# A change to a kernel

A Trainium2 kernel in raw Bass. Each change is traced through the code before it is run; then its result is given, and at the end why.

## The inputs

From the reference program:

~~~python
D_MODEL = 1024
BATCH = 1
SEQ = 1024
DEPTH = 1
N_MIXERS = 3
RMS_EPS = 1e-6
BLOCK = 128
NEG = -1e30
SWA_HEAD_DIM = 64
SWA_HEADS = D_MODEL // SWA_HEAD_DIM
SWA_KV_HEADS = SWA_HEADS // 8
SWA_GROUP = SWA_HEADS // SWA_KV_HEADS
WINDOW = 128
SB_HEAD_DIM = 64
SB_HEADS = D_MODEL // SB_HEAD_DIM
RET_QK_DIM = 256
RET_HEADS = D_MODEL // RET_QK_DIM
RET_V_DIM = 2 * RET_QK_DIM
D_FF = 4 * D_MODEL
N_A = len(range(0, DEPTH, N_MIXERS))
N_B = len(range(1, DEPTH, N_MIXERS))
N_C = len(range(2, DEPTH, N_MIXERS))
DEPTH_2 = 2
GRID_W = 64
CTX_LEN = 256
EPS = 1e-6
A_WIDTH = D_MODEL // 2
A_CONV_W = 31
B_GROUPS = 4
B_WIDTH = D_MODEL // 2
B_GROUP_DIM = B_WIDTH // B_GROUPS
C_WIDTH = D_MODEL // 2
C_CONV_W = 3
HEAD_DIM = 64
N_Q_HEADS = (D_MODEL // 2) // HEAD_DIM
N_KV_HEADS = max(N_Q_HEADS // 4, 1)
Q_GROUP = N_Q_HEADS // N_KV_HEADS
ATT_WIDTH = N_Q_HEADS * HEAD_DIM
KV_WIDTH = N_KV_HEADS * HEAD_DIM
ROPE_BASE = 10000.0
NEG_INF = -1e30
EVEN_MIX = A_WIDTH + B_WIDTH
def setup_inputs(seed=0):
    out = dict(first_inputs(seed))
    for name, value in second_inputs(seed + 1).items():
        if name != "x":
            out[name + "_2"] = value
    return out
def setup_inputs(seed=0):
    import zlib
    import numpy as np
    out = dict(_drawn_inputs(seed))
    spreads = {}
    factors = {'attn_norm': 5.591,
     'mlp_norm': 3.002,
     'final_norm': 2.846,
     'swa_sinks': 10.853,
     'ctx_2': 45.437,
     'c_ctx_2': 2.942,
     'e_norm_2': 8.0,
     'e_b_mod_2': 5.342,
     'e_a_conv_b_2': 8.0,
     'e_a_ln_g_2': 8.0,
     'e_a_ln_b_2': 8.0,
     'e_a_pw_b_2': 8.0,
     'o_norm_2': 7.615,
     'o_b_mod_2': 3.609,
     'o_sink_2': 8.0,
     'final_norm_2': 24.672}
    for name, (base, spread) in spreads.items():
        noise = np.random.default_rng([zlib.crc32(name.encode()), seed]).standard_normal(out[name].shape)
        drawn = base * np.exp(spread * noise) if base else spread * noise
        out[name] = __import__('jax').numpy.asarray(drawn.astype(out[name].dtype))
    for name, factor in factors.items():
        out[name] = (out[name] * factor).astype(out[name].dtype)
    return out
~~~

## The kernel

This version passes the check below. Parts that the changes do not touch are left out, as marked.

~~~python
from contextlib import ExitStack
import concourse.bass as bass
from concourse import mybir
ALU = mybir.AluOpType
ACT = mybir.ActivationFunctionType
F32 = mybir.dt.float32
F32R = mybir.dt.float32r
BF16 = mybir.dt.bfloat16
P = 128
D = 1024
KC = D // P
SEQ = 1024
CTX = 256
TOK = SEQ + CTX
TN = 512
NB = SEQ // P
HALF = 4
TAPS = 31
CG_FACTOR = 4.0
PAD = TAPS // 2
CONV_IN = PAD + SEQ + PAD + CTX + PAD
CONV_OUT = SEQ + PAD + CTX
# ... lines 23 to 31 left out
PARAMS = [("attn_norm", 8), ("mlp_norm", 8), ("final_norm", 8), ("e_norm", 8), ("o_norm", 8),
          ("final_norm2", 8), ("b_mod", 48), ("conv_w", HALF * TAPS), ("conv_b", 4), ("ln_g", 4),
# ... lines 34 to 42 left out
KB = 1024
# ... lines 44 to 46 left out
A_R = A_WHL + 16 * KB
# ... lines 48 to 59 left out
def build(nc, t):
    es = ExitStack()
    def sb(name, shape, at, dtype=F32):
        n = 4 if dtype != BF16 else 2
        for s in shape:
            n *= s
        assert at + n <= A_END, (name, at, n)
        return nc.alloc_sbuf_tensor_at(name, [P, *shape], dtype, offset=at)
    def sem(name):
        return es.enter_context(nc.semaphore(name))
    with es:
# ... lines 71 to 93 left out
        raw_loaded = [sem(f"raw_loaded{i}") for i in range(R)]
        weights_hi = sem("weights_hi")
        weights_split = sem("weights_split")
        units_begun = sem("units_begun")
# ... lines 98 to 141 left out
        norm_sems = {v: sem("norm_" + v) for v in NORM_STEPS}
        norm_counts = dict.fromkeys(NORM_STEPS, 0)
        SQ_SLOTS, V_SLOTS = 3, 4
        squares_done, squares_added, squares_count = sem("squares_done"), sem("squares_added"), [0]
        class Squares:
# ... lines 147 to 159 left out
            def dve(self, dve, j, slot, ti, n):
                dve.wait_ge(squares_done, j + (self.squared0 + 1))
                dve.wait_ge(squares_added, j + (self.added0 + self.FREE))
                dve.tensor_tensor(self.acc[:, ti, 0:n], self.acc[:, ti, 0:n], self.sq[:, slot, 0:n], ALU.add)\
                    .then_inc(squares_added, 1)
        class Norm:
# ... lines 166 to 317 left out
            def low(self, eng, j, signal):
# ... lines 319 to 322 left out
                if self.shift and not self.pool_low(j):
                    eng.scalar_tensor_tensor(L, v, self.shift(c, ti), H, ALU.add, ALU.subtract).then_inc(signal, 1)
# ... lines 325 to 396 left out
        def run_jobs(pe, base, jobs, tiles, rhs, bank_of, done, drained, norm=None, paired=0, between=None, ready=None,
# ... lines 398 to 400 left out
            steps = [(j, k) for k in range(KC) for j in range(paired)]
            steps += [(j, k) for j in range(paired, len(jobs)) for k in range(KC)]
            opened = set()
            for j, k in steps:
# ... lines 405 to 412 left out
                if norm and (ti, k) not in opened:
                    opened.add((ti, k))
# ... lines 415 to 433 left out
        def pcol(name, c):
            return par[:, PC[name] + c:PC[name] + c + 1]
# ... lines 436 to 452 left out
        bias_loaded = sem("bias_loaded")
        par_loaded, vz1_zero = sem("par_loaded"), sem("vz1_zero")
        x_loaded = [sem(f"x_loaded{i}") for i in range(4)]
        x_squares = Squares("x_squares", TILES1, A_R + 96 * KB)
        norm1 = Norm("norm1", lambda c, ti: h[:, c, TN * ti:TN * ti + TN], TILES1,
                     lambda c, ti: pcol("attn_norm", c), None,
# ... lines 459 to 461 left out
        consts_set, qkv_done, qkv_hi, qkv_drained = (sem("consts_set"), sem("qkv_done"), sem("qkv_hi"),
                                                      sem("qkv_drained"))
# ... lines 464 to 521 left out
        def qkv_dve(dve):
# ... lines 523 to 562 left out
            for at, n, scale in ((0, 4, 8.0), (4, 4, 8.0 * CG_FACTOR), (8, 4, 8.0), (12, 4, 8.0 * CG_FACTOR), (16, 8, 8.0)):
                dve.tensor_scalar(sink8[:, at:at + n], par[:, PC["sinks"] + at:PC["sinks"] + at + n], scale, None, ALU.mult)
# ... lines 565 to 579 left out
        def mixed_attention(name, steps, X, pairs, t_tiles, chunks, heads, W, QH, QL, KH, KL, vzH, vzL, in1, sink_of, logits,
# ... lines 581 to 584 left out
            (s_done, s_free, t_done, p_hi, p_lo, pv_done, o_hi, neg_ready, exp_done,
             den_ready, rden_ready, normed0, normed1, v_done, v_hi, v_lo, step1) = (
                sem(f"{name}_{x}") for x in (
                    "s_done s_free t_done p_hi p_lo pv_done o_hi neg_ready exp_done "
                    "den_ready rden_ready normed0 normed1 v_done v_hi v_lo step1").split())
            o_lo = out_lows or sem(name + "_o_lo")
            vz_zero = zeroed or sem(name + "_vz_zero")
            gated, shifted, added = (sem(name + "_" + v) for v in ("gated", "shifted", "added")) if gate else (None,) * 3
            N, nslots = len(steps), len(pT)
            heads_all = 8 if chain_max else 16
            tidx = [0]
            for st in steps:
                tidx.append(tidx[-1] + len(t_tiles(st)))
            NP = len(pairs(steps[0]))
            bulk_pe, bulk_act, bulk_dve, bulk_sp, bulk_urgent = bulk
            plan = []
            for k in range(N + 2):
                for x in range(X):
# ... lines 603 to 606 left out
                    if k >= 2:
                        slot.turns = [(k - 2, y) for y in (2 * x, 2 * x + 1) if y < len(t_tiles(steps[k - 2]))]
# ... lines 609 to 620 left out
            def finished(i):
                tiles = weighed(i)
                return tiles[-1][0] if tiles and tiles[-1][1] == len(t_tiles(steps[tiles[-1][0]])) - 1 else None
# ... lines 624 to 634 left out
            def o_bank(k):
                c0, nc_ = chunks(steps[k])
# ... lines 637 to 639 left out
            def o_dst(a, k):
                c0, nc_ = chunks(steps[k])
                return a[:, c0:c0 + nc_, steps[k][0] * P:steps[k][0] * P + P]
# ... lines 643 to 645 left out
            def att_sp(sp):
                fill = Filler(bulk_sp(sp))
                def gate_load(k):
                    if k >= 2:
                        sp.wait_ge(gated, k - 1)
                    sp.dma_start(gate["tile"](k % 2), gate["source"](steps[k])).then_inc(gate["loaded"][k % 2], 16)
# ... lines 652 to 661 left out
            def att_pe(pe):
# ... lines 663 to 669 left out
                def scores(k, p):
                    g = 2 * (k * NP + p)
                    if q_ready and p == 0:
                        q_ready(pe, steps[k])
                    if g + 2 > S_RING:
                        pe.wait_ge(s_free, g + 2 - S_RING)
                    n = steps[k][0]
                    q = slice(n * P, n * P + P)
                    for halves in zip(*pairs(steps[k])[p]):
# ... lines 679 to 687 left out
                def turn(k, x):
                    g = tidx[k] + x
                    vb, off, hss, mults = t_tiles(steps[k])[x]
# ... lines 691 to 702 left out
                def weigh(k, x):
                    g = tidx[k] + x
                    vb, off, hss, mults = t_tiles(steps[k])[x]
# ... lines 706 to 711 left out
                    for y, (kv, c0, c1) in enumerate(mults):
                        f = slice(64 * kv, 64 * kv + P)
                        if gate:
                            pe.matmul(o_half(k, kv), (vzH, vzL)[kv][:, vb, 64 * (1 - kv):64 * (1 - kv) + P], tH[:, c0:c1],
                                      start=x == 0 and y == 0, stop=False)
                            m = pe.matmul(o_half(k, kv), (vzH, vzL)[kv][:, vb, f], tL[:, c0:c1], start=False,
                                          stop=x == len(t_tiles(steps[k])) - 1 and y == len(mults) - 1)
                            continue
                        _, m = mm3(pe, o_bank(k), vzH[:, vb, f], vzL[:, vb, f], tH[:, c0:c1], tL[:, c0:c1],
                                   x == 0 and y == 0, x == len(t_tiles(steps[k])) - 1 and y == len(mults) - 1)
# ... lines 722 to 736 left out
            def att_dve(dve):
# ... lines 738 to 750 left out
                def logit(k, p):
                    for y, tile in enumerate(pairs(steps[k])[p]):
# ... lines 753 to 756 left out
                        for hs, kv, c, col, w, off, boff in tile:
# ... lines 758 to 763 left out
                            m = dve.tensor_tensor_reduce(
                                out=logits[:, k % 3, hs, off:off + w], in0=banks[:, g % S_RING, boff:boff + w],
                                in1=in1(head, off, w, steps[k]), scale=1.0, scalar=init, op0=ALU.add, op1=ALU.max,
# ... lines 767 to 773 left out
                def neg_max(k):
                    c0, nc_ = chunks(steps[k])
                    s0 = PC["o_sink"] if chain_max else PC["sinks"]
                    dve.wait_ge(s_free, 2 * NP * (k + 1))
                    dve.tensor_scalar(stat[:, NEG, k % 3, 0:heads], stat[:, mx, k % 3, 0:heads], -0.125 / factor(steps[k]), None, ALU.mult)\
# ... lines 779 to 781 left out
                    dve.tensor_tensor(stat[:, ES, k % 3, 0:heads].rearrange("p (c v) -> p c v", v=2),
                                      stat[:, NEG, k % 3, 0:heads].rearrange("p (c v) -> p c v", v=2), sk, ALU.add)\
                        .then_inc(neg_ready, 1)
                def denominators(k):
                    total = stat[:, SUM, k % 3, 0:heads]
                    dve.wait_ge(exp_done, k + 1)
                    dve.tensor_tensor(total, total, stat[:, ES, k % 3, 0:heads], ALU.add).then_inc(den_ready, 1)
# ... lines 789 to 791 left out
                    lo, hi = ranges(steps[k])
# ... lines 793 to 796 left out
                def gate_out(k):
# ... lines 798 to 804 left out
                    for kv in range(2):
                        mine = slice(64 * kv, 64 * kv + 64)
                        m = dve.tensor_tensor(gate["tmp"][mine], o_half(k, kv)[mine].rearrange("p (c q) -> p c q", q=P),
                                              gate["other"][mine], ALU.add)
# ... lines 809 to 835 left out
            def att_act(act):
# ... lines 837 to 866 left out
                def exponentials(k, which):
# ... lines 868 to 870 left out
                    lo, hi = ranges(steps[k])
                    for hs in which:
                        src = logits[:, k % 3, hs, lo:hi]
                        m = act.activation(src, src, ACT.Exp, bias=stat[:, NEG, k % 3, hs:hs + 1], scale=0.125 / factor(steps[k]),
# ... lines 875 to 892 left out
            def att_pool(pool):
# ... lines 894 to 896 left out
                def divide(k):
                    pool.wait_ge(rden_ready, k + 1)
                    lo, hi = ranges(steps[k])
# ... lines 900 to 909 left out
        x_again, wo_done, wo_drained, swa_o_lo = sem("x_again"), sem("wo_done"), sem("wo_drained"), sem("swa_o_lo")
# ... lines 911 to 962 left out
        def heads_act(act):
            for c in range(4):
                for ti in range(2):
                    yield (2 * c + ti + 1) * 4
                    act.wait_ge(qkv_done, 12 + 2 * c + ti + 1)
                    act.activation(aH[:, 4 + c, TN * ti:TN * ti + TN], fill_bank(2 * c + ti), ACT.Copy, scale=CG_FACTOR).then_inc(qkv_hi, 1)
# ... lines 969 to 977 left out
        def heads_dve(dve):
            for c in range(4):
                for ti in range(2):
                    yield (2 * c + ti + 1) * 4
                    dve.wait_ge(qkv_hi, 10 + 2 * c + ti + 1)
                    dst = slice(TN * ti, TN * ti + TN)
                    dve.scalar_tensor_tensor(aL[:, 4 + c, dst], fill_bank(2 * c + ti), CG_FACTOR, aH[:, 4 + c, dst].bitcast(F32),
# ... lines 985 to 995 left out
        def residual_dve(dve):
            for j, (v, f, ti) in enumerate(WO_TILES):
# ... lines 998 to 1001 left out
                dst = hm[:, 2 * (v % 4) + f, TN * ti:TN * ti + TN]
                dve.tensor_tensor(dst, fill_bank(8 + j), dst, ALU.add).then_inc(wo_drained, 1)
# ... lines 1004 to 1045 left out
        norm2 = Norm("norm2", lambda c, ti: hm[:, c, TN * ti:TN * ti + TN], TILES1,
                     lambda c, ti: pcol("mlp_norm", c), None,
# ... lines 1048 to 1053 left out
        (cvec_silu, up_done, up_drained, a_hi, a_sq, a_lo, down_done, down_drained, mod_sum) = (
            sem(x) for x in ("cvec_silu up_done up_drained a_hi a_sq a_lo down_done down_drained "
                             "mod_sum").split())
        mlp_squares = Squares("mlp_squares", TILES1, A_R + 48 * KB)
        mod_loaded = [sem(f"mod_loaded{i}") for i in range(MODS)]
# ... lines 1059 to 1107 left out
        def mlp_dve(dve):
# ... lines 1109 to 1124 left out
                        split_lo(dve, base + 2 + 16 * q + 2 * i + s)
                    for m in range(MODS):
                        dve.wait_ge(mod_loaded[m], (q * 4 + i + 1) * 16)
                        n = 12 * q + 3 * i + m
                        for v in range(2):
                            dve.wait_ge(mod_sum, 2 * n + v + 5)
                            dve.scalar_tensor_tensor(
                                mod_junk[:], mod_w[:, m, :], 1.0, cvec[:, v, :], ALU.mult, ALU.mult,
                                accum_out=modv[:, bass.ds(12 * q + 3 * i + m, 1), v:v + 1].rearrange("p a n -> p (a n)"))\
                                .then_inc(mod_sum, 1)
            def down(q, squares=None):
                for i in range(0, 4):
                    for s in range(2):
                        for ti in range(2):
                            j = q * 16 + (2 * i + s) * 2 + ti
                            dve.wait_ge(down_done, j + 1)
                            dst = hm[:, bass.ds(2 * i + s, 1), TN * ti:TN * ti + TN].rearrange("p a n -> p (a n)")
                            dve.tensor_tensor(dst, bank(4 + s * 2 + ti), dst, ALU.add).then_inc(down_drained, 1)
                            if squares:
                                squares.dve(dve, (2 * i + s) * 2 + ti, ti, ti, TN)
                        split_lo(dve, base + 2 + 16 * q + 8 + 2 * i + s)
            for q in range(0, QUARTERS - 1):
                hidden(q)
                down(q)
            hidden(QUARTERS - 1)
            mlp_squares.start(dve)
            down(QUARTERS - 1, mlp_squares)
        def mlp_pe(pe):
            norm2.pe(pe)
            pe.sem_inc(up_drained, 4)
            pe.sem_inc(down_drained, 4)
            def up(q, first):
                for i in range(first, 4):
                    for s in range(2):
                        linear_unit(pe, base + 16 * q + 2 * i + s, q * 16 + (2 * i + s) * 2, KC, TILES1, hl(mH, mL),
                                    lambda ti: s * 2 + ti, up_done, up_drained)
            def down(q):
                for i in range(0, 4):
                    for s in range(2):
                        linear_unit(pe, base + 16 * q + 8 + 2 * i + s, q * 16 + (2 * i + s) * 2, KC, TILES1, hl(aH, aL),
                                    lambda ti: 4 + s * 2 + ti, down_done, down_drained,
                                    lambda pe, ti, k: pe.wait_ge(a_lo, q * 16 + (2 * k + ti + 1 + R_SLOTS)))
            first_pair(pe, base, TILES1, hl(mH, mL), lambda s, ti: s * 2 + ti, up_done, norm2)
            up(0, 1)
            norm2.wait(pe, "rstd_ready", 2)
            down(0)
            for q in range(1, QUARTERS):
                up(q, 0)
                down(q)
        A_X = A_R
        A_U = A_R + 41 * KB
        A_B = A_R + 121 * KB
        A_M = A_R + 161 * KB
        def both(name, chunks, at, dtype=F32):
            a = sb(name, [chunks, SEQ], at, dtype)
            return a, sb(name + "c", [chunks, CTX], at + chunks * SEQ * 4, dtype)
        def tile_of(pair, c, ti):
            return pair[0][:, c, TN * ti:TN * ti + TN] if ti < 2 else pair[1][:, c, :]
        def hl2(pairH, pairL):
            return lambda part, k, c0, n: tile_of(pairL if part else pairH, k, c0 // TN)
        x = (h, sb("xc", [KC, CTX], A_X + 32 * KB))
        u2H, u2L = both("u2H", KC, A_U, F32R), both("u2L", KC, A_U + 40 * KB, F32R)
        xs_d = nc.dram_tensor("x_scratch", (P, KC, SEQ), F32).ap()
        gates_d = nc.dram_tensor("gates_scratch", (KC, P, TOK), F32).ap()
        x2_d = nc.dram_tensor("x2_scratch", (P, KC, SEQ), F32).ap()
        ag_d = nc.dram_tensor("ag_scratch", (P, HALF, SEQ), F32).ap()
        def vec(ti):
            return 1 if ti == 2 else 0
        def mod_norm(name, layer, tmp, x_ready, squares=None):
            return Norm(name, lambda c, ti: tile_of(x, c, ti), TILES2,
                        lambda c, ti: gmod[:, layer, c, vec(ti):vec(ti) + 1],
                        lambda c, ti: modv[:, 24 * layer + c, vec(ti):vec(ti) + 1],
                        lambda part, c, ti: tile_of(u2L if part else u2H, c, ti), tmp, sum_banks=(6, 7, 5), x_ready=x_ready,
                        squares=squares, sum_order=None if squares else [2, 0, 1])
        sig = sb("sig", [TOK], A_M)
        val = sb("val", [TOK], A_M + 5 * KB)
        bt = sb("bt", [TOK], A_M + 10 * KB)
        bf = sb("bf", [SEQ], A_M + 15 * KB)
        conv_in = sb("conv_in", [HALF, CONV_IN], A_X)
        CO_AT = A_X + (HALF * CONV_IN * 4 + 31) // 32 * 32
# ... lines 1205 to 1213 stand in the diff
                     None, None, A_M, out32=lambda c, ti: h[:, c, TN * ti:TN * ti + TN], sum_banks=(0, 1), squares=mlp_squares)
        def x_final(eng, c, ti):
            if ti < 2:
                norm3.wait(eng, "ready", ti * KC + c + 1)
            else:
                eng.wait_ge(ctx_loaded, 16)
        norm4 = mod_norm("norm4", 0, A_B, x_final)
        E0, T3 = W0["ein"], len(TILES2)
        MAIN0, CTX0 = PAD, PAD + SEQ + PAD
        CTX_OUT = SEQ + PAD
        E_FREE = 6
        def ein_sp(sp):
            sp.wait_ge(up_done, QUARTERS * 16)
            sp.dma_start(x[1][:], t["ctx"]).then_inc(ctx_loaded, 16)
            norm3.wait(sp, "ready", 2 * KC)
            sp.dma_start(xs_d, h[:]).then_inc(x_spilled, 16)
            loads(sp, "ein", "ein")
        def ein_act(act):
            act.sem_inc(gate_stored[0], 16)
            act.sem_inc(gate_stored[1], 16)
            norm3.act(act)
            norm4.act(act)
            def drain(i, s, ti, dst, func):
                j = (2 * i + s) * T3 + ti
                act.wait_ge(ein_done, j + 1)
                act.activation(dst, bank(s * T3 + ti, TILES2[ti][1]), func).then_inc(ein_drained, 1)
            for i in range(0, HALF):
                act.wait_ge(ci_ready, i + 1)
                for s, (dst, func) in enumerate(((sig, ACT.Sigmoid), (val, ACT.Copy))):
                    for ti, (c0, n) in enumerate(TILES2):
                        drain(i, s, ti, dst[:, c0:c0 + n], func)
                    split_hi(act, E0 + 2 + 2 * i + s)
            act.wait_ge(ci_ready, HALF + 1)
            def gate(i, s, buf):
                act.wait_ge(gate_stored[s], 16 * i + 16)
                for ti, (c0, n) in enumerate(TILES2):
                    drain(i + 4, s, ti, buf[:, c0:c0 + n], ACT.Silu)
# ... lines 1251 to 1267 stand in the diff
            norm4.pool(pool)
            pool.wait_ge(x_spilled, 16)
# ... lines 1270 to 1275 stand in the diff
                dve.tensor_tensor(modv[:, :, v], modv[:, :, v], par[:, PC["b_mod"]:PC["b_mod"] + 48], ALU.add)\
                    .then_inc(mod_step, 1)
            dve.wait_ge(mod_step, 2)
            for layer, name in enumerate(("e_norm", "o_norm")):
# ... lines 1280 to 1287 stand in the diff
            dve.sem_inc(b_lo, 1)
            def product(c):
                dve.wait_ge(ein_drained, (2 * c + 2) * T3 + E_FREE)
                dve.tensor_tensor(conv_in[:, c, MAIN0:MAIN0 + SEQ], sig[:, 0:SEQ], val[:, 0:SEQ], ALU.mult)
                dve.tensor_tensor(conv_in[:, c, CTX0:CTX0 + CTX], sig[:, SEQ:TOK], val[:, SEQ:TOK], ALU.mult)\
                    .then_inc(ci_ready, 1)
# ... lines 1294 to 1313 stand in the diff
                    tap = steps[c]
                    src = conv_in[:, c, tap:tap + CONV_OUT]
                    dst = conv_out[:, c, :]
                    w = par[:, PC["conv_w"] + c * TAPS + tap:PC["conv_w"] + c * TAPS + tap + 1]
                    if tap == 0:
                        dve.wait_ge(ci_ready, c + 2)
                        dve.tensor_scalar(dst, src, w, pcol("conv_b", c), ALU.mult, ALU.add).then_inc(conv_step, 1)
                    else:
                        dve.wait_ge(conv_step, latest[c] + 1)
                        dve.scalar_tensor_tensor(dst, src, w, dst, ALU.mult, ALU.add).then_inc(conv_step, 1)
                    steps[c], latest[c] = tap + 1, tapped[0]
                    tapped[0] += 1
            for v in range(20):
                if v < 16:
                    if v == 1:
                        dve.wait_ge(consts_set, 4 + 3)
                    if v < 8 and v % 2:
                        product(v // 2)
                    split_lo(dve, E0 + v + 2)
                    taps(7, min((v + 1) // 2, HALF))
                else:
# ... lines 1335 to 1340 stand in the diff
            norm4.pe(pe)
            linear(pe, E0, 20, TILES2, hl2(u2H, u2L), ein_done, ein_drained, norm4)
        LN_SQ = 4
        ZC = 10
        zH = sb("zH", [ZC, D], A_U, F32R)
        zL = sb("zL", [ZC, D], A_U + 40 * KB, F32R)
        sH = sb("sH", [HALF, CONV_OUT], A_X, F32R)
        sL = sb("sL", [HALF, CONV_OUT], CO_AT, F32R)
        sq = sb("ln_sq", [LN_SQ, TN], A_M)
        rs = sb("ln_rs", [TOK], A_M + 8 * KB)
        STILES = [(0, TN), (TN, TN), (CTX_OUT, CTX)]
        (sum_done, centred, ln_sq_ready, ln_sq_used, ln_rms, ln_rstd, ln_v, ln_silu, s_hi, s_lo, z_done, z_hi,
         z_lo) = (sem("ln_" + v) for v in "sum_done centred sq_ready sq_used rms rstd v silu s_hi s_lo z_done z_hi z_lo".split())
        Z_BANKS, MEAN_BANKS = (6, 0), (2, 5, 4)
        jobs = [(ti, c) for ti in range(3) for c in range(HALF)]
        fH = sb("fH", [HALF, TOK], A_B, F32R)
        fL = sb("fL", [HALF, TOK], A_B + 20 * KB, F32R)
        yH, yL = both("yH", KC, A_U, F32R), both("yL", KC, A_U + 40 * KB, F32R)
        gt = sb("gt", [2, TOK], A_M + 19 * KB)
        gv = sb("gv", [3, TN], A_M + 13 * KB)
        (dft_done, f_hi, f_lo, mix_done, mix_v, y_hi, y_lo) = (sem(v) for v in
                                                               "dft_done f_hi f_lo mix_done mix_v y_hi y_lo".split())
        gate_loaded = [sem("gate_loaded0"), sem("gate_loaded1")]
        ODD, MOD2, MOD0 = (6, 7, 2, 0), (4, 5), (1, 3)
        def strided(r, m):
            return lambda f, g: f[:, g, 0:SEQ].rearrange("p (n m) -> p n m", m=m)[:, :, r]
        fjobs = [(ODD[g], 0, 512, g, strided(1, 2), 1.0) for g in range(4)]
        fjobs += [(MOD2[g // 2], 256 * (g % 2), 256, g, strided(2, 4), 1.0) for g in range(4)]
        fjobs += [(MOD0[g // 2], 256 * (g % 2), 256, g, strided(0, 4), 1.0) for g in range(4)]
        fjobs += [(MOD2[g // 2], 256 * (g % 2), 256, g, lambda f, g: f[:, g, SEQ:TOK], 2.0) for g in range(4)]
        mjobs = [(4 + g, 4 + g, None, ti) for g in range(4) for ti in range(3)] + \
                [(f, f, pcol("pw_b", f), ti) for f in range(4) for ti in range(3)]
        def four_sp(sp):
            order = [4, 5, 6, 7, 0, 1, 2, 3]
            for s in range(2):
                sp.wait_ge(gate_stored[s], 16 * 5)
            for i, g in enumerate(order):
                if i == 2:
                    for u in range(W0["dft"] + 2, W0["pw"] + 2):
                        load_unit(sp, u)
                if i == 6:
                    load_unit(sp, W0["eout"])
                if i == 7:
                    load_unit(sp, W0["eout"] + 1)
                if i >= 2:
                    sp.wait_ge(mix_v, 3 * (i - 1))
# ... lines 1387 to 1393 stand in the diff
                    m = pe.matmul(bank(MEAN_BANKS[ti], n), ones[:], conv_out[:, c, c0:c0 + n], start=c == 0, stop=c == HALF - 1)
                m.then_inc(sum_done, 1)
            def square_sum(j):
                ti, c = jobs[j]
                if j == HALF:
                    pe.wait_ge(centred, len(jobs))
                pe.wait_ge(ln_sq_ready, j + 1)
                pe.matmul(bank(3 + ti, TILES2[ti][1]), ones[:], sq[:, j % LN_SQ, 0:TILES2[ti][1]], start=c == 0,
                          stop=c == HALF - 1).then_inc(ln_sq_used, 1)
            for z in range(ZC):
                if z >= 2:
                    pe.wait_ge(z_lo, 2 * (z - 1))
                for g in range(HALF):
                    w = slice(z * P, z * P + P)
                    f, m = mm3(pe, banks[:, Z_BANKS[z % 2] + g // 2, (g % 2) * 256:(g % 2) * 256 + 256],
                               bH[:, g, w], bL[:, g, w], cdsH[:], cdsL[:], True, True)
                    if z == 0 and g == 0:
                        f.then_inc(units_begun, 1)
                    if g % 2:
                        m.then_inc(z_done, 1)
                if z >= 1:
                    square_sum(z - 1)
            for j in range(ZC - 1, len(jobs)):
                square_sum(j)
            pe.wait_ge(z_lo, 2 * (ZC - 1))
            def begin(u):
                pe.wait_ge(weights_split, u + 1)
                return u % R
            D0 = W0["dft"]
            for tc in range(4):
                slot = begin(D0 + tc)
                for g in range(HALF):
                    if tc == 0 and g == 3:
                        pe.wait_ge(z_lo, 2 * ZC)
                    for part in range(2):
                        zw = slice(g * 256 + part * P, g * 256 + part * P + P)
                        ww = slice(part * 512, part * 512 + 512)
                        f, m = mm3(pe, bank(ODD[g]), zH[:, tc, zw], zL[:, tc, zw], wH[:, slot, ww], wL[:, slot, ww],
                                   tc == 0 and part == 0, tc == 3 and part == 1)
                        if tc and g == 0 and part == 0:
                            f.then_inc(units_begun, 1)
                    if tc == 3:
                        m.then_inc(dft_done, 1)
            for half in range(3):
                u = D0 + 4 + min(half, 1)
                slot = begin(u) if half < 2 else u % R
                if half == 0:
                    pe.wait_ge(ln_rms, 3)
                if half == 2:
                    pe.wait_ge(f_lo, 8)
                for g in range(HALF):
                    for tc in range(2):
                        for part in range(2):
                            zw = slice(g * 256 + part * P, g * 256 + part * P + P)
                            ww = slice(tc * 512 + part * 256, tc * 512 + part * 256 + 256)
                            b = (MOD2, MOD0, MOD2)[half][g // 2]
                            f, m = mm3(pe, banks[:, b, 256 * (g % 2):256 * (g % 2) + 256], zH[:, 4 + 2 * half + tc, zw],
                                       zL[:, 4 + 2 * half + tc, zw], wH[:, slot, ww], wL[:, slot, ww],
                                       tc == 0 and part == 0, tc == 1 and part == 1)
                            if g == 0 and tc == 0 and part == 0 and half < 2:
                                f.then_inc(units_begun, 1)
                    m.then_inc(dft_done, 1)
            for j, (_, _, bias, ti) in enumerate(mjobs):
                oc, (c0, n) = j // 3, TILES2[ti]
                if oc < 4:
                    u, blocks, rhs = W0["fw"], [oc], lambda part, k, g=oc: (fL if part else fH)[:, g, c0:c0 + n]
                else:
                    o, m_ = STILES[ti]
                    u, blocks = W0["pw"] + (oc - 4) // 2, [4 * (oc % 2) + k for k in range(4)]
                    rhs = lambda part, k: (sL if part else sH)[:, k, o:o + m_]
                slot = begin(u)
                if oc == 4 and ti == 0:
                    pe.wait_ge(s_lo, len(jobs))
                if j < 6:
                    pe.wait_ge(f_lo, 16)
                else:
                    pe.wait_ge(mix_v, j - 5)
                for k, blk in enumerate(blocks):
                    w = slice(blk * P, blk * P + P)
                    f, m = mm3(pe, bank(j % 6, n), wH[:, slot, w], wL[:, slot, w], rhs(0, k), rhs(1, k), k == 0,
# ... lines 1474 to 1477 left out
        def four_act(act):
            def square(j):
# ... lines 1480 to 1484 left out
                act.activation(sq[:, j % LN_SQ, 0:n], conv_out[:, c, c0:c0 + n], ACT.Square).then_inc(ln_sq_ready, 1)
# ... lines 1486 to 1496 left out
            for ti, (c0, n) in enumerate(STILES):
                act.wait_ge(ln_sq_used, (ti + 1) * HALF)
                act.activation(rs[:, TILES2[ti][0]:TILES2[ti][0] + n], bank(3 + ti, n), ACT.Sqrt, bias=eps[:, 0:1], scale=1.0 / 512)\
                    .then_inc(ln_rms, 1)
            for j, (ti, c) in enumerate(jobs):
                c0, n = STILES[ti]
                v = conv_out[:, c, c0:c0 + n]
                act.wait_ge(ln_v, j + 1)
                act.activation(v, v, ACT.Silu, bias=pcol("ln_b", c)).then_inc(ln_silu, 1)
# ... lines 1506 to 1511 left out
            for j, (b, o, n, g, dst, scale) in enumerate(fjobs):
# ... lines 1513 to 1515 left out
                act.activation(dst(fH, g), banks[:, b, o:o + n], ACT.Copy, scale=scale).then_inc(f_hi, 1)
# ... lines 1517 to 1523 left out
        def four_dve(dve):
            for j, (ti, c) in enumerate(jobs):
                c0, n = STILES[ti]
                dve.wait_ge(sum_done, ti + 1)
                v = conv_out[:, c, c0:c0 + n]
                dve.scalar_tensor_tensor(v, bank(MEAN_BANKS[ti], n), -1.0 / 512, v, ALU.mult, ALU.add).then_inc(centred, 1)
# ... lines 1530 to 1535 left out
            for ti, (c0, n) in enumerate(STILES):
# ... lines 1537 to 1539 left out
                for c in range(HALF):
                    v = conv_out[:, c, c0:c0 + n]
                    dve.scalar_tensor_tensor(v, v, pcol("ln_g", c), rs[:, TILES2[ti][0]:TILES2[ti][0] + n], ALU.mult, ALU.mult).then_inc(ln_v, 1)
            split_lo(dve, W0["dft"] + 3)
            for j, (ti, c) in enumerate(jobs):
                c0, n = STILES[ti]
                dve.wait_ge(s_hi, j + 1)
                dve.tensor_tensor(sL[:, c, c0:c0 + n], conv_out[:, c, c0:c0 + n], sH[:, c, c0:c0 + n].bitcast(F32),
# ... lines 1548 to 1550 left out
            for j, (b, o, n, g, dst, scale) in enumerate(fjobs):
                dve.wait_ge(f_hi, j + 1)
                dve.scalar_tensor_tensor(dst(fL, g), banks[:, b, o:o + n], scale, dst(fH, g).bitcast(F32), ALU.mult,
# ... lines 1554 to 1561 left out
            for j, (yc, gc, bias, ti) in enumerate(mjobs):
# ... lines 1563 to 1570 left out
                else:
                    dve.scalar_tensor_tensor(gv[:, j % 3, 0:n], bank(j % 6, n), bias, g, ALU.add, ALU.mult)\
# ... lines 1573 to 1578 left out
        eout_done, eout_drained = sem("eout_done"), sem("eout_drained")
        x_back = sem("x_back")
        eout_squares = Squares("eout_squares", TILES2, A_B)
# ... lines 1582 to 1597 left out
        def eout_dve(dve):
            eout_squares.start(dve)
            dve.wait_ge(x_back, 32)
            for i in range(0, 4):
                for s in range(2):
                    for ti, (c0, n) in enumerate(TILES2):
                        dve.wait_ge(eout_done, (2 * i + s) * T3 + ti + 1)
                        f = bass.ds(2 * i + s, 1)
                        dst = (h[:, f, c0:c0 + n] if ti < 2 else x[1][:, f, :]).rearrange("p a n -> p (a n)")
                        g = modv[:, bass.ds(2 * i + (16 + s), 1), vec(ti):vec(ti) + 1].rearrange("p a n -> p (a n)")
                        dve.scalar_tensor_tensor(dst, bank(s * T3 + ti, n), g, dst, ALU.mult, ALU.add)\
# ... lines 1609 to 1615 left out
        qH = sb("qH", [HALF, SEQ], A_B, F32R)
        qL = sb("qL", [HALF, SEQ], A_B + 16 * KB, F32R)
        k2H = sb("k2H", [TOK], A_B + 32 * KB, F32R)
        mask = sb("mask", [3 * P], A_B + 37 * KB)
        zeros = sb("zeros", [2 * P], A_B + 37 * KB + 1536)
# ... lines 1621 to 1631 left out
        S = {v: sem("o_" + v) for v in names}
        norm5 = mod_norm("norm5", 1, A_M, None, eout_squares)
        def oin_sp(sp):
            sp.wait_ge(eout_drained, 8 * T3 + 2 * T3)
            sp.dma_start(x2_d, h[:]).then_inc(x_spilled, 16)
# ... lines 1637 to 1672 left out
        def oin_act(act):
# ... lines 1674 to 1681 left out
            def rot_hi(n0, ti, dst):
                act.wait_ge(S["rot_v"], n0 + ti + 1)
                act.copy(dst, rv[:, ti, :]).then_inc(S["q_hi"], 1)
# ... lines 1685 to 1715 left out
        def oin_dve(dve):
# ... lines 1717 to 1720 left out
            def rot(n0, ti):
# ... lines 1722 to 1730 left out
                dve.tensor_tensor(rv[:, ti, :], rt[:, ti, :], rr[:, ti, :], ALU.add).then_inc(S["rot_v"], 1)
# ... lines 1732 to 1755 left out
            dve.wait_ge(x_spilled, 32)
# ... lines 1757 to 1822 left out
        def branch_dve(dve):
# ... lines 1824 to 1826 left out
            for i in range(HALF):
# ... lines 1828 to 1839 left out
                for tap in range(3):
                    yield piece(i, 1, 1) + 1 + tap
                    w = par[:, PC["c_conv_w"] + 3 * i + tap:PC["c_conv_w"] + 3 * i + tap + 1]
                    if tap == 0:
                        dve.tensor_scalar(c[:], prod[:, 0:SEQ], w, None, ALU.mult).then_inc(S["c_step"], 1)
                    else:
                        dve.wait_ge(S["c_step"], 3 * i + tap)
                        dve.scalar_tensor_tensor(c[:], prod[:, tap:tap + SEQ], w, c[:], ALU.mult, ALU.add)\
# ... lines 1848 to 1890 left out
        win_o_lo = sem("win_o_lo")
        win_sp, win_pe, win_dve, win_act, win_pool = mixed_attention(
# ... lines 1893 to 1896 left out
                        gate={"tmp": gated_out[:], "other": other_out[:], "tile": lambda i: gate_tile[:, i], "loaded": gate_loaded,
                              "stored": (S["ag_stored"], 5 * 16), "room": (x_spilled, 32),
                              "source": lambda st: ag_d[:, 2 * st[1]:2 * st[1] + 2, st[0] * P:st[0] * P + P]},
                        chain_max=True, waits=[(S["q_lo"], 10)], out_lows=win_o_lo, vz_free=(S["q_lo"], 10))
        oout_done, oout_drained, xo_scaled, stored = sem("oout_done"), sem("oout_drained"), sem("xo_scaled"), sem("stored")
# ... lines 1902 to 1915 left out
        def oout_dve(dve):
            oout_squares.start(dve)
            dve.wait_ge(x_back, 32 + 16)
            for i in range(0, 4):
                for s in range(2):
                    for ti in range(2):
                        dve.wait_ge(oout_done, (2 * i + s) * 2 + ti + 1)
                        dst = xo[:, bass.ds(2 * i + s, 1), TN * ti:TN * ti + TN].rearrange("p a n -> p (a n)")
                        g = modv[:, bass.ds(2 * i + (40 + s), 1), 0:1].rearrange("p a n -> p (a n)")
                        dve.scalar_tensor_tensor(dst, bank(s * 2 + ti), g, dst, ALU.mult, ALU.add)\
# ... lines 1926 to 1930 left out
        def oout_act(act):
            def square(i, s):
                for ti in range(2):
# ... lines 1934 to 1937 left out
                    act.activation(c, c, ACT.Copy, scale=par[:, bass.ds(2 * i + (PC["final_norm2"] + s), 1)])\
# ... lines 1939 to 2101 left out
~~~

## The check

Each version is built for the chip and then run in the instruction-level simulator with its race detector on. The run must end, and the outputs must be finite and agree with the reference within bounds. A version can fail by a data race, a semaphore race, a deadlock, NaN or inf, wrong values, a read of memory that it has not written, or a refusal by the build. The simulator fills memory that was never written with NaN and refuses most reads of bytes that still belong to an earlier tile. The race detector takes semaphore waits and drains, with what follows from them, as order. Queue order serves between TensorE's matmuls and transposes, except in the row-tile case below; on another engine it does not order a compute instruction's write after an earlier compute instruction's read, whatever the distance. It also counts as data races, when nothing orders them, two engines on one PSUM bank and 32-partition quadrant, reads included; two matmuls from different row tiles of one tiling mode into one bank and quadrant; and two Pool instructions in which different Q7 cores both read or both write the same 16 partitions, the cores being counted from each operand's start partition. A wait on an engine's compute instruction covers its earlier compute instructions. Most reads of SBUF or PSUM bytes last written under another tensor's name are refused, padding included.

## Change 1, to the kernel above

~~~diff
--- before.py
+++ after.py
@@ -1205,9 +1205,14 @@
         conv_out = sb("conv_out", [HALF, CONV_OUT], CO_AT)
         bH = sb("bH", [HALF, TOK], A_B, F32R)
         bL = sb("bL", [HALF, TOK], A_B + 20 * KB, F32R)
-        (ctx_loaded, x_spilled, mod_ready, mod_step, ein_done, ein_drained, ci_ready, conv_step,
-         folded, fold_step, b_hi, b_lo) = (sem(v) for v in (
-             "ctx_loaded x_spilled mod_ready mod_step ein_done ein_drained ci_ready conv_step folded "
+        SIDE = 16
+        SIDE_TAPS = range(TAPS - SIDE, TAPS)
+        side_sum = sb("side_sum", [CONV_OUT], A_B + 40 * KB - 5184)
+        side_tap = [sb("side_tap0", [CONV_OUT], A_B + 20 * KB - 5184), sb("side_tap1", [CONV_OUT], A_B + 40 * KB - 2 * 5184)]
+        side_scaled, side_added = sem("side_scaled"), sem("side_added")
+        (ctx_loaded, x_spilled, mod_step, ein_done, ein_drained, ci_ready, conv_step,
+         fold_step, b_hi, b_lo) = (sem(v) for v in (
+             "ctx_loaded x_spilled mod_step ein_done ein_drained ci_ready conv_step "
              "fold_step b_hi b_lo").split())
         gate_stored = [sem("gate_stored0"), sem("gate_stored1")]
         norm3 = Norm("norm3", lambda c, ti: hm[:, c, TN * ti:TN * ti + TN], TILES1, lambda c, ti: pcol("final_norm", c),
@@ -1251,17 +1256,26 @@
                 act.wait_ge(ein_drained, ((i + 4) * 2 + s) * T3 + T3 + E_FREE)
                 act.dma_start(gates_d[bass.ds(2 * i + s, 1)].rearrange("a p f -> p (a f)"), buf[:])\
                     .then_inc(gate_stored[s], 16)
+            def scale_tap(n):
+                c, tap = HALF - 1, SIDE_TAPS[n]
+                dst = side_tap[(n - 1) % 2][:] if n else side_sum[:]
+                if n > 2:
+                    act.wait_ge(side_added, n - 2)
+                act.activation(dst, conv_in[:, c, tap:tap + CONV_OUT], ACT.Copy, scale=pcol("conv_w", c * TAPS + tap))\
+                    .then_inc(side_scaled, 1)
             for i in range(0, 4):
                 for s, buf in enumerate((sig, val)):
                     gate(i, s, buf)
                     split_hi(act, E0 + 10 + 2 * i + s)
+                    for n in range(2):
+                        scale_tap(2 * (2 * i + s) + n)
             for v in range(4):
                 i, s = divmod(v, 2)
                 act.wait_ge(b_lo, v + 1)
                 for ti, (c0, n) in enumerate(TILES2):
                     drain(i + 8, s, ti, bt[:, c0:c0 + n], ACT.Copy)
                 split_hi(act, E0 + 18 + v)
-                act.wait_ge(folded, v + 1)
+                act.wait_ge(fold_step, 3 * v + 3)
                 act.copy(bH[:, v, 0:SEQ], bf[:]).then_inc(b_hi, 1)
                 act.copy(bH[:, v, SEQ:TOK], bt[:, SEQ:TOK]).then_inc(b_hi, 1)
         def ein_pool(pool):
@@ -1270,6 +1284,11 @@
             norm4.wait_ready(pool, 3 * KC)
             for at in (0, MAIN0 + SEQ, CTX0 + CTX):
                 pool.memset(conv_in[:, :, at:at + PAD], 0.0).then_inc(consts_set, 1)
+            for n in range(1, SIDE):
+                pool.wait_ge(side_scaled, n + 1)
+                if n > 1:
+                    pool.wait_ge(side_added, n - 1)
+                pool.tensor_tensor(side_sum[:], side_sum[:], side_tap[(n - 1) % 2][:], ALU.add).then_inc(side_added, 1)
         def ein_dve(dve):
             norm3.dve(dve)
             for v in range(2):
@@ -1280,8 +1299,8 @@
                 for v in range(2):
                     m = dve.scalar_tensor_tensor(gmod[:, layer, :, v], modv[:, 24 * layer + 8:24 * layer + 16, v], 1.0,
                                                  par[:, PC[name]:PC[name] + 8], ALU.add, ALU.mult)
-                    m.then_inc(mod_ready, 1)
-            dve.wait_ge(mod_ready, 4)
+                    m.then_inc(mod_step, 1)
+            dve.wait_ge(mod_step, 2 + 4)
             norm3.wait(dve, "ready", 2 * KC)
             norm4.dve(dve)
             dve.sem_inc(ci_ready, 1)
@@ -1294,20 +1313,21 @@
             def fold(g):
                 dve.wait_ge(ein_drained, (g + 17) * T3 + E_FREE)
                 dve.tensor_tensor(bf[:, 0:512], bt[:, 0:512], bt[:, 512:1024], ALU.subtract).then_inc(fold_step, 1)
-                dve.wait_ge(fold_step, 2 * g + 1)
+                dve.wait_ge(fold_step, 3 * g + 1)
                 dve.tensor_tensor(bt[:, 0:512], bt[:, 0:512], bt[:, 512:1024], ALU.add).then_inc(fold_step, 1)
-                dve.wait_ge(fold_step, 2 * g + 2)
+                dve.wait_ge(fold_step, 3 * g + 2)
                 dve.tensor_tensor(bf[:, 512:768], bt[:, 0:256], bt[:, 256:512], ALU.subtract)
-                dve.tensor_tensor(bf[:, 768:1024], bt[:, 0:256], bt[:, 256:512], ALU.add).then_inc(folded, 1)
+                dve.tensor_tensor(bf[:, 768:1024], bt[:, 0:256], bt[:, 256:512], ALU.add).then_inc(fold_step, 1)
             def fold_low(g):
                 dve.wait_ge(b_hi, 2 * g + 2)
                 dve.tensor_tensor(bL[:, g, 0:SEQ], bf[:], bH[:, g, 0:SEQ].bitcast(F32), ALU.subtract)
                 dve.tensor_tensor(bL[:, g, SEQ:TOK], bt[:, SEQ:TOK], bH[:, g, SEQ:TOK].bitcast(F32), ALU.subtract)\
                     .then_inc(b_lo, 1)
             steps, tapped, latest = [0] * HALF, [0], [-1] * HALF
+            TAPS_OF = [TAPS] * (HALF - 1) + [TAPS - SIDE]
             def taps(n, chunks):
                 for _ in range(n):
-                    open_ = [c for c in range(chunks) if steps[c] < TAPS]
+                    open_ = [c for c in range(chunks) if steps[c] < TAPS_OF[c]]
                     if not open_:
                         return
                     c = min(open_, key=lambda c: latest[c])
@@ -1335,6 +1355,11 @@
                     fold(v - 16)
                     split_lo(dve, E0 + v + 2)
                     taps(4 if v < 18 else HALF * TAPS, HALF)
+                    if v == 17:
+                        dve.wait_ge(side_added, SIDE - 1)
+                        dve.wait_ge(conv_step, latest[HALF - 1] + 1)
+                        dve.tensor_tensor(conv_out[:, HALF - 1, :], conv_out[:, HALF - 1, :], side_sum[:], ALU.add)\
+                            .then_inc(conv_step, 1)
                     fold_low(v - 16)
         def ein_pe(pe):
             norm3.pe(pe)
@@ -1387,7 +1412,7 @@
                 sp.dma_start(gt[:, i % 2, :], gates_d[g]).then_inc(gate_loaded[i % 2], 16)
         def four_pe(pe):
             pe.wait_ge(ein_drained, 20 * T3 + E_FREE)
-            pe.wait_ge(conv_step, HALF * TAPS)
+            pe.wait_ge(conv_step, HALF * TAPS - SIDE + 1)
             pe.wait_ge(b_lo, 1 + HALF)
             for ti, (c0, n) in enumerate(STILES):
                 for c in range(HALF):
~~~

### Trace

1. The diff, hunk by hunk.
- Declarations: `side_sum` and two `side_tap` tensors of [CONV_OUT] overlaid on bH/bL; semaphores `side_scaled` and `side_added`; `mod_ready` and `folded` dropped from both the tuple and the string.
- ein_act: `scale_tap(n)`, two calls per gate unit, reads conv_in chunk 3; the `folded` wait becomes `fold_step >= 3v+3`.
- ein_pool: 15 in-place adds into `side_sum`.
- ein_dve: `mod_ready` merged into `mod_step`; `fold_step` now rises three per fold; chunk 3 gets 15 taps; a merge add at v == 17.
- four_pe: the `conv_step` threshold becomes HALF * TAPS - SIDE + 1.

2. Declarations. The string holds ten names and the tuple ten, in the same order. Two semaphores go and two come, so the total is unchanged. CONV_OUT = 1024+15+256 = 1295, so each row is 5180 bytes in a 5184-byte step, a multiple of 32. Offsets from A_B are: tap0 15296–20476, tap1 30592–35772, sum 35776–40956. The three do not overlap each other. bH chunks lie at 0, 5120, 10240 and 15360; bL chunks at 20480, 25600, 30720 and 35840. Thus tap0 covers the last 64 bytes of bH chunk 2 and most of chunk 3. tap1 covers the last 128 bytes of bL chunk 1 and most of chunk 2. The sum covers the last 64 bytes of bL chunk 2 and most of chunk 3. All end inside the 40 KiB that bH and bL already occupy.

3. Does the first ACT write hit live norm4 temporaries? `mod_norm("norm4", 0, A_B, x_final)` puts them at A_B. Before any gate, ACT runs `act.wait_ge(ci_ready, HALF + 1)`. The value 5 needs the `sem_inc` plus four products, and product(3) follows `norm4.dve` on DVE. Pool's norm4 work precedes its memsets, and DVE waits `consts_set` 4 + 3 before product(0). Both engines' earlier accesses are therefore covered. ACT's own norm4 results feed DVE, Pool or PE before `ein_done`, although the Norm body is left out. Nothing printed leaves one open.

4. Is chunk 3 of conv_in whole when ACT reads it? `src` is `tap:tap + CONV_OUT`, with taps 15 to 30: 15..1309 first, 30..1324 last, and CONV_IN = 15+1024+15+256+15 = 1325. No access runs out. The data come from product(3), covered by `ci_ready` 5. The pads 1039..1053 and 1310..1324 come from Pool memsets; ACT has no direct wait on `consts_set`, but DVE's wait on 7 precedes the products that raise `ci_ready`. The order carries through.

5. ACT and Pool handshake. n=0 writes `side_sum`; n=1 tap0; n=2 tap1; n=3 tap0 after `side_added >= 1`, which is Pool's add of n=1. Middle: n=8 writes tap1 after 6, the add of n=6, which used tap1. Last: n=15 writes tap0 after 13, the add of n=13 on tap0. The calls give 2*(2*3+1)+1 = 15 as the last n, so all 16 exist.
Pool at n=1 waits `side_scaled` 2, covering the sum's first write and tap0. At n=8 it waits 9 and `side_added` 7; at n=15, 16 and 14. Its self-wait orders each read of `side_sum` after the previous write; the Trainium skill warns that consecutive Pool instructions are no barrier between Q7 cores, and here a wait stands and the cores keep their own partitions. Each semaphore has one incrementing engine. Operands are all SBUF fp32, legal for Pool.
The scale is a [P,1] operand from `par`, which the Trainium skill's ScalarE page allows; Copy applies it.

6. `mod_step`: two increments, wait 2, then 2 layers * 2 = 4 more, wait 6. All are DVE's. It closes.

7. `fold_step`: fold(0) gives 1, 2, 3 with self-waits 1 and 2, and ACT waits 3. fold(2): self-waits 7 and 8, ACT waits 9. fold(3): 10, 11, ACT 12. The unsignalled `bf[:, 512:768]` write precedes the signalled one and is covered. The next fold cannot raise it early: its drains wait for `b_lo`, raised by fold_low.

8. Does a bH or bL write land on the side buffers too early?
- v=16: fold_low(0) writes bytes 20480–25600, and bH chunks 0 and 1 end at 10240. No overlap.
- v=17: fold_low(1) reaches 30720, touching tap1. DVE has just waited `side_added` 15, so Pool's last read of tap1 (n=14) is finished.
- v=18: ACT writes bH chunk 2, touching tap0, after `fold_step` 9; that increment is issued on DVE behind the wait for 15. fold_low(2) overwrites the head of `side_sum`, which DVE itself read at v=17. Queue order is not enough for a write after a read, but fold(2)'s own `wait_ge(fold_step, 7)` and the wait on `b_hi` 6 are on later events that cover the merge add.
- v=19 follows likewise.
Each read of `side_sum` and `side_tap` finds bytes last written under its own name, since no bH or bL write to them comes sooner; later bH/bL reads see full rewrites of every chunk.

9. Tap accounting. TAPS_OF is 31, 31, 31, 15: 108 taps. v=1..15 issue at most 105, and `taps(HALF * TAPS)` at v=17 finishes the rest. Then the merge waits `latest[HALF - 1] + 1`, which orders it after chunk 3's last tap, and raises `conv_step` to 109. four_pe waits 124 - 16 + 1 = 109. Bias enters once, at tap 0; taps 0..14 on DVE and 15..30 on the side make 31 with none repeated. Column `conv_w + 93 + tap` agrees with DVE's. Only the summation order changes.

10. Can the merge hang? It needs 15 Pool adds, hence 16 ACT scales, all issued before ACT's v loop. DVE reaches v=17 only after fold(0), itself after ACT's v=0 drains, so ACT is already past them. Pool needs only ACT and its own memsets, done before DVE's v=1. The gate units' ACT waits on `side_added` depend on Pool alone. No cycle.

11. Later reuse. sH overlays conv_in on ACT after the chain scale, Pool add, merge, `conv_step` 109, PE sums, DVE centring. fH over A_B follows PE's work on bH and bL. Both stand behind the merge.

12. No fault is found. The riskiest access is the reuse of bL chunk 2's bytes over `side_sum`, closed by `dve.wait_ge(fold_step, 3 * g + 1)` together with the wait `side_added, SIDE - 1`. Left-out uses of the dropped names remain the small doubt. The forecast is that the version builds, ends and agrees with the reference.

Verdict before the run: it passes the check (chance of passing: 89 in 100).

### Result

The version passed the check. It also gave the right result on a Trainium2 chip.

## Why change 1 passed

A near version failed with a data race:

~~~text
RaceCondition: Single-core race (core 0)
WRITE(bL_114) without proper synchronization with prior op WRITE(side_sum_115) which is Pool instruction #120, but this WRITE is only synchronized with Pool instructions through #118.
Prior Instruction I-892 :  PL TensorTensor wait:S[side_added]>=14 out=[dt.float32@side_sum_115_set:[[1295, 128], [1, 1295]]] in=[dt.float32@side_sum_115_set:[[1295, 128], [1, 1295]], dt.float32@side_tap_116_set:[[2590, 128], [1, 1295]]] op=AluOpType.add  update:S[side_added]++1
[cut]
~~~

From that version to this one:

~~~diff
--- before.py
+++ after.py
@@ -1208,6 +1208,6 @@
         SIDE = 16
         SIDE_TAPS = range(TAPS - SIDE, TAPS)
-        side_sum = sb("side_sum", [CONV_OUT], A_B + 20 * KB)
-        side_tap = sb("side_tap", [2, CONV_OUT], A_B + 26 * KB)
+        side_sum = sb("side_sum", [CONV_OUT], A_B + 40 * KB - 5184)
+        side_tap = [sb("side_tap0", [CONV_OUT], A_B + 20 * KB - 5184), sb("side_tap1", [CONV_OUT], A_B + 40 * KB - 2 * 5184)]
         side_scaled, side_added = sem("side_scaled"), sem("side_added")
         (ctx_loaded, x_spilled, mod_step, ein_done, ein_drained, ci_ready, conv_step,
@@ -1259,5 +1259,5 @@
             def scale_tap(n):
                 c, tap = HALF - 1, SIDE_TAPS[n]
-                dst = side_tap[:, (n - 1) % 2, :] if n else side_sum[:]
+                dst = side_tap[(n - 1) % 2][:] if n else side_sum[:]
                 if n > 2:
                     act.wait_ge(side_added, n - 2)
@@ -1289,5 +1289,5 @@
                 if n > 1:
                     pool.wait_ge(side_added, n - 1)
-                pool.tensor_tensor(side_sum[:], side_sum[:], side_tap[:, (n - 1) % 2, :], ALU.add).then_inc(side_added, 1)
+                pool.tensor_tensor(side_sum[:], side_sum[:], side_tap[(n - 1) % 2][:], ALU.add).then_inc(side_added, 1)
         def ein_dve(dve):
             norm3.dve(dve)
@@ -1356,5 +1356,5 @@
                     split_lo(dve, E0 + v + 2)
                     taps(4 if v < 18 else HALF * TAPS, HALF)
-                    if v == 18:
+                    if v == 17:
                         dve.wait_ge(side_added, SIDE - 1)
                         dve.wait_ge(conv_step, latest[HALF - 1] + 1)
~~~

The change could most easily break where `fold_low` writes `bL` over bytes that Pool's side chain still uses. In the near version `side_sum` stood at `A_B + 20 * KB`, bytes 20480–25660, exactly where `bL` chunk 0 (20480–25600) begins, and the wait on `side_added` came at `v == 18`. `fold_low(0)` at v=16 therefore wrote there behind no wait on the last add.

The message fits. Instruction #120 waits `side_added` >= 14, so it is the add n=15. DVE knew Pool only through #118, likely n=13, because ACT's n=15 waits for `side_added` 13 and DVE waits on ACT's `b_hi`. The racing write is likely `fold_low(0)`; the message does not name the chunk.

Here all three buffers lie clear of `bH` chunks 0 and 1 and `bL` chunk 0. The first overlapping write is `fold_low(1)`, ending at 30720 over `side_tap1` from 30592. It follows `dve.wait_ge(side_added, SIDE - 1)` at v=17. ACT's copy into `bH` chunk 2 waits for `fold_step` 9, raised by DVE after that wait. The deciding rule, that the write needs an order after Pool's last accesses, comes from the check and the message.

The trace in hindsight. The forecast was right. Step 8 decided it, on the overlaps recounted in step 2.

Step 9 is false in "`taps(HALF * TAPS)` at v=17 finishes the rest": `taps(4 if v < 18 else HALF * TAPS, HALF)` gives 4 at v=17. v=1 to 15 issue 15 * 7 = 105 taps and v=16 issues the last 3, reaching 108. The merge thus still follows every tap, and the 109 stands.

Steps 3 and 11 rested partly on left-out lines (the Norm body, later writers). The pass settles those doubts for the simulator; the correct chip run is separate evidence.

To carry over. When scratch for a chain across engines is overlaid on a later output, lay the output's chunks over the scratch in bytes and check that the wait for the chain's last step precedes the first chunk write that overlaps.
